# A change to a kernel

A Trainium2 kernel in Tile for eight cores. Each change is traced through the code before it is run; then its result is given, and at the end why.

## The inputs

From the reference program:

~~~python
D_MODEL = 1024
BATCH = 1
SEQ = 256
DEPTH = 2
N_HEADS = 4
HEAD_DIM = 64
V_DIM = 2 * HEAD_DIM
ATTN_QK = N_HEADS * 2 * HEAD_DIM
ATTN_V = N_HEADS * V_DIM
ROPE_THETA = 10000.0
Q_BLOCK = 128
CONV_CH = 512
CONV_K = 31
CONV_PAD = (CONV_K - 1) // 2
IN_SPLITS = (ATTN_QK, 2 * ATTN_QK, 2 * ATTN_QK + ATTN_V,
             2 * ATTN_QK + ATTN_V + 2 * CONV_CH)
IN_COLS = 2 * ATTN_QK + ATTN_V + 2 * CONV_CH + 2 * D_MODEL
D_FF = 2816
N_EXPERTS = 8
TOP_K = 2
D_EXPERT = 3584
N_DENSE = (DEPTH + 1) // 2
N_MOE = DEPTH // 2
PLE_DIM = 256
EPS = 1e-6
kernel_name = "hybrid_diffattn_conformer_moe_encoder"
_drawn_inputs = setup_float32
def setup_float32(seed: int = 0) -> dict:
    key = jax.random.key(0)
    ks = iter(jax.random.split(key, 40))
    def w(shape, fan_in):
        return jax.random.normal(next(ks), shape, jnp.float32) * (fan_in ** -0.5)
    def gain(shape):
        return 1.0 + 0.02 * jax.random.normal(next(ks), shape, jnp.float32)
    def bias(shape, scale=0.02):
        return scale * jax.random.normal(next(ks), shape, jnp.float32)
    return {
        "x": jax.random.normal(next(ks), (BATCH, SEQ, D_MODEL), jnp.float32),
        "p": jax.random.normal(next(ks), (DEPTH, BATCH, SEQ, PLE_DIM), jnp.float32),
        "g_mix": gain((DEPTH, D_MODEL)),
        "w_in": w((DEPTH, D_MODEL, IN_COLS), D_MODEL),
        "lam": 0.1 * jax.random.normal(next(ks), (DEPTH, 4, HEAD_DIM), jnp.float32),
        "g_subln": gain((DEPTH, V_DIM)),
        "w_attn_out": w((DEPTH, ATTN_V, D_MODEL), ATTN_V),
        "conv_w": w((DEPTH, CONV_K, CONV_CH), CONV_K),
        "conv_b": bias((DEPTH, CONV_CH)),
        "conv_ln_g": gain((DEPTH, CONV_CH)),
        "conv_ln_b": bias((DEPTH, CONV_CH)),
        "w_conv_out": w((DEPTH, CONV_CH, D_MODEL), CONV_CH),
        "w_o": w((DEPTH, D_MODEL, D_MODEL), D_MODEL),
        "g_ffn": gain((DEPTH, D_MODEL)),
        "w_ff_gu": w((N_DENSE, D_MODEL, 2 * D_FF), D_MODEL),
        "w_ff_down": w((N_DENSE, D_FF, D_MODEL), D_FF),
        "w_router": w((N_MOE, D_MODEL, N_EXPERTS), D_MODEL),
        "b_router": bias((N_MOE, N_EXPERTS), 0.01),
        "we_gu": w((N_MOE, N_EXPERTS, D_MODEL, 2 * D_EXPERT), D_MODEL),
        "we_down": w((N_MOE, N_EXPERTS, D_EXPERT, D_MODEL), D_EXPERT),
        "g_ple": gain((DEPTH, D_MODEL)),
        "w_ple_gate": w((DEPTH, D_MODEL, D_MODEL), D_MODEL),
        "w_ple_proj": w((DEPTH, PLE_DIM, D_MODEL), PLE_DIM),
        "g_final": gain((D_MODEL,)),
    }
def setup_float32(seed=0):
    import zlib
    import numpy as np
    out = dict(_drawn_inputs(seed))
    spreads = {}
    factors = {'g_subln': 12.343,
     'conv_ln_g': 5.968,
     'conv_ln_b': 13.487,
     'b_router': 39.6,
     'g_ple': 54.07,
     'g_final': 8.339,
     'g_ffn': 4.422}
    for name, (base, spread) in spreads.items():
        noise = np.random.default_rng([zlib.crc32(name.encode()), seed]).standard_normal(out[name].shape)
        drawn = base * np.exp(spread * noise) if base else spread * noise
        out[name] = __import__('jax').numpy.asarray(drawn.astype(out[name].dtype))
    for name, factor in factors.items():
        out[name] = (out[name] * factor).astype(out[name].dtype)
    return out
def setup_inputs():
    return {k: jnp.asarray(v).astype(jnp.bfloat16) for k, v in setup_float32(0).items()}
~~~

## The kernel

This version passes the check below. Parts that the changes do not touch are left out, as marked.

~~~python
import math
import numpy as np
import concourse.bass as bass
from concourse import mybir
F32, F16, BF, I32 = mybir.dt.float32, mybir.dt.float16, mybir.dt.bfloat16, mybir.dt.int32
AF, ALU, AX = mybir.ActivationFunctionType, mybir.AluOpType, mybir.AxisListType
RG = [list(range(8))]
EPS = 1e-6
KB = 1024
def input_shard_spec():
    A = ("core_a", "core_b", "hbm")
    return {
        "p": (None, None, A, None),
        "w_attn_out": (None, None, A),
        "w_conv_out": (None, None, A),
        "w_o": (None, A, None),
        "w_ff_down": (None, A, None),
        "we_gu": (None, ("core_a", "core_b"), None, None),
        "we_down": (None, ("core_a", "core_b"), "hbm", None),
        "conv_w": (None, None, ("core_a", "core_b")),
        "conv_b": (None, ("core_a", "core_b")),
    }
def _consts():
    ident = np.eye(128, dtype=np.float32)
    perm = np.zeros((128, 128), np.float32)
    for d in range(128):
        if d % 64 < 32:
            perm[d + 32, d] = -1.0
        else:
            perm[d - 32, d] = 1.0
    tri = np.triu(np.ones((128, 128), np.float32), 1)
# ... lines 32 to 37 left out
def kernel(tc, ins, outs):
# ... lines 39 to 49 left out
    with es:
# ... lines 51 to 57 left out
        def ps(shape, dt=F32, tag=None):
            if tag is None:
                tag = f"ps{bank[0] % bank[1]}"
                bank[0] += 1
            return pp.tile(shape, dt, name="ps", tag=tag)
        loads = []
        capk = [3000]
        def load(o, i):
# ... lines 66 to 72 left out
            if loads:
                tc.add_manual_dep(
# ... lines 75 to 81 left out
            for prev, nb in reversed(loads):
                tot += nb
                if tot > cap and prev is not ins_:
                    tc.add_manual_dep(
# ... lines 86 to 92 left out
        def mm(o, l, r, start=True, stop=True):
            return nc.tensor.matmul(o, lhsT=l, rhs=r, start=start, stop=stop)
        V, S, G = nc.vector, nc.scalar, nc.gpsimd
        def spin(n, dep):
            p0 = ps([128, 256])
            for j in range(n):
                mm(p0[0 : dep.shape[1]], dep, c16[:, 128:384] if dep.dtype == F16 else onesb2, j == 0, j == n - 1)
        def table(fn, dep):
            S.activation(warm[0:1, 0:1], dep, fn, scale=0.0)
        def rstd_from(s_, shape, bias, back=True):
            r = tp.tile(shape, F32, name="rt", tag="t")
            S.activation(r[:], s_, AF.Sqrt, bias=bias)
            if back:
                table(AF.Tanh, r[0:1, 0:1])
            y = tp.tile(shape, F32, name="ry", tag="t")
            V.reciprocal(y[:], r[:])
            return y
        x = ins["x"][0]
        x_sb = big.tile([128, 2, 1024], BF, name="x_sb", offset=64 * KB)
        c16 = cp.tile([128, 640], F16, name="c16")
        vrow = cp.tile([56, 128], BF, name="vrow")
        vrow2 = cp.tile([18, 128], BF, name="vrow2")
        warm = cp.tile([1, 8], F32, name="warm")
        V.memset(warm[:], 0.0)
        cwr = cp.tile([62, 128], BF, name="cwr")
        wrf = cp.tile([128, 8, 8], F32, name="wrf")
        lamr = big.tile([128, 512], BF, name="lamr", offset=74 * KB)
        gsr = cp.tile([128, 2, 128], BF, name="gsr")
        br = cp.tile([32, 8], BF, name="br")
        oh = cp.tile([128, 2, 8], F32, name="oh")
        prs = [wk.tile([32, 256], BF, name=f"pr{i}", tag=f"oo{i}") for i in range(2)]
        cs2 = cp.tile([128, 2, 384], F16, name="cs2")
        csv = cs_d.rearrange("p (t n) -> p t n", t=2)
        D = nc.sync.dma_start
# ... lines 127 to 133 left out
        def load_vecs_a():
            G.dma_start(out=vrow2[0:2, :], in_=ins["conv_b"][:, :])
            for nm, r0 in (("conv_ln_g", 2), ("conv_ln_b", 10)):
                G.dma_start(out=vrow2[r0 : r0 + 8, :], in_=ins[nm].rearrange("i (h p) -> (i h) p", p=128))
            G.dma_start(out=gsr[:].rearrange("p i e -> p (i e)"), in_=ins["g_subln"].rearrange("i e -> (i e)").partition_broadcast(128))
        def load_vecs_b():
            D(out=vrow[16:32, :], in_=ins["g_ffn"].rearrange("i (k p) -> (i k) p", p=128))
            D(out=vrow[32:48, :], in_=ins["g_ple"].rearrange("i (k p) -> (i k) p", p=128))
            D(out=vrow[48:56, :], in_=ins["g_final"].rearrange("(k p) -> k p", p=128))
            D(out=xo[:], in_=x[bass.ds(pid * 32, 32), :])
            for i in range(2):
                D(out=prs[i][:], in_=ins["p"][i, 0])
            D(out=br[:], in_=ins["b_router"][0].partition_broadcast(32))
            for e in range(2):
                D(out=oh[:, e, :], in_=oh_d[bass.ds(head * 2 + e, 1), :].rearrange("a e -> (a e)").partition_broadcast(128))
        xo = cp.tile([32, 1024], BF, name="xo", tag="row2k")
        W = [dict(), dict()]
        def pump(q, kb=None, gate=None):
            done = 0
            while kb is None or done < kb:
                nxt = next(q, None)
                if nxt is None:
                    return
                ins_ = load(*nxt)
                if gate is not None:
                    tc.add_manual_dep(
                        ins_.ins,
                        gate.ins.name,
                        mybir.DependencyInfo(mybir.DependencyClass.Sync, mybir.DependencyReason.DATA),
                        reason="gate",
                    )
                    gate = None
                done += loads[-1][1] // KB
        def chain(*gs):
            for g in gs:
                yield from g
        def load_mixer(i):
# ... lines 171 to 179 left out
            ):
                t = big.tile([128, 8, n], BF, name=f"{nm}{i}", offset=o)
                o += 16 * n
                c0 = 0
                for off, c in subs:
                    for k in range(0, 8, 4 if i else 8):
                        k1 = k + (4 if i else 8)
                        yield t[:, k:k1, c0 : c0 + c], win[:, k:k1, bass.ds(off, c)]
                    c0 += c
# ... lines 189 to 193 left out
            t = big.tile([128, 4, 128], BF, name=f"ao{i}", offset=o)
# ... lines 195 to 197 left out
            t = big.tile([128, 4, 128], BF, name=f"co{i}", offset=o)
# ... lines 199 to 201 left out
            t = big.tile([128, 1024], BF, name=f"wo{i}", offset=o)
            yield t[:], ins["w_o"][i]
            w["wo"] = t
        def load_ple(i, o):
            t = big.tile([128, 8, 1024], BF, name=f"plg{i}", offset=o)
            W[i]["plg"] = t
            v = ins["w_ple_gate"][i].rearrange("(k p) c -> p k c", p=128)
            for k in range(8):
                yield t[:, k, :], v[:, k, :]
            t = big.tile([128, 2, 1024], BF, name=f"plp{i}", offset=o + 16 * KB)
            for k in range(2):
                yield t[:, k, :], ins["w_ple_proj"][i, k * 128 : k * 128 + 128, :]
            W[i]["plp"] = t
# ... lines 215 to 217 left out
        fgu = big.tile([128, 8, 2, 352], BF, name="fgu", offset=100 * KB)
# ... lines 219 to 222 left out
        fdn = big.tile([128, 3, 1024], BF, name="fdn", offset=94 * KB)
# ... lines 224 to 227 left out
        E = [dict(gu=[], dn=[]) for _ in range(2)]
        base, dbase = (0, 84 * KB), (56 * KB, 28 * KB)
        def load_gu(e, c):
            t = big.tile([128, 8, 2, 256], BF, name=f"gu{e}_{c}", offset=base[e] + c * 8 * KB)
            E[e]["gu"].append(t)
            v = ins["we_gu"][0, e].rearrange("(k p) c -> p k c", p=128)
            for s in range(2):
                for k in range(0, 8, 4):
                    yield (
                        t[:, k : k + 4, s, :],
                        v[:, k : k + 4, bass.ds(qb * 1792 + s * 3584 + c * 256, 256)],
                    )
        def load_dn(e, c):
            t = big.tile([128, 2, 1024], BF, name=f"dn{e}_{c}", offset=dbase[e] + c * 4 * KB)
            E[e]["dn"].append(t)
            for k in range(2):
                r = c * 256 + k * 128
                yield t[:, k, :], ins["we_down"][0, e, r : r + 128, :]
        hT = [
            big.tile([128, 8, 8, 32], F16, name="hT0", offset=88 * KB),
            cp.tile([128, 8, 8, 32], F16, name="hT1", tag="hT1"),
        ]
        def xprep(fill):
            ssq = []
            for j in range(2):
                t = wk.tile([128, 1], F32, name=f"ssq{j}")
                junk = big.tile([128, 1024], F16, name=f"junk{j}", offset=(70 + 2 * j) * KB)
                if j:
# ... lines 256 to 258 left out
                    )
                else:
                    S.activation(junk[:], x_sb[:, j, :], AF.Square, scale=1.0 / 32, accum_out=t[:])
                ssq.append(t)
# ... lines 263 to 265 left out
            for j in range(2):
                rst = wk.tile([128, 1], F32, name=f"rst{j}")
                V.reciprocal(rst[:], ssq[j][:])
                dg = big.tile([128, 2, 128], F16, name=f"dg{j}", offset=68 * KB + j * 512)
# ... lines 270 to 279 left out
        def xevac(q):
            j, kk, p0 = xpp[q]
            V.tensor_tensor(
                hT[0][:, 4 * j : 4 * j + 4, kk * 4 : kk * 4 + 4, :].rearrange("p r k i -> p k r i"),
                p0[:].rearrange("p k (r i) -> p k r i", r=4),
                gmix(0)[:, kk * 4 : kk * 4 + 4].unsqueeze(2).unsqueeze(3).to_broadcast([128, 4, 4, 32]),
                ALU.mult,
            )
# ... lines 288 to 291 left out
        idb = cp.tile([128, 128], BF, name="idb")
        onesh = cp.tile([128, 2, 128], F16, name="onesh")
        onesb = cp.tile([128, 128], BF, name="onesb")
        onesf = cp.tile([128, 128], F32, name="onesf")
        onesl = cp.tile([128, 128], BF, name="onesl")
        onesb2 = onesb[:].unsqueeze(1).to_broadcast([128, 2, 128])
        epsc = cp.tile([128, 1], F32, name="epsc")
        V.memset(epsc[:], EPS)
        epsc2 = cp.tile([128, 1], F32, name="epsc2")
# ... lines 301 to 311 left out
        vec = cp.tile([128, 58], F32, name="vec")
        gfin = vec[:, 48:56]
        cw = cp.tile([128, 62], F32, name="cw")
        gsb = cp.tile([128, 2, 128], F32, name="gsb")
        lnh = cp.tile([128, 16], F32, name="lnh")
        lamp = big.tile([128, 4, 64], F32, name="lamp", offset=75 * KB)
        lams = cp.tile([128, 4], F32, name="lams")
        nlam = cp.tile([128, 2], F32, name="nlam")
        pT = cp.tile([128, 2, 2, 32], BF, name="pT")
        xT = cp.tile([128, 8, 32], F32, name="xT")
        def make_diag(i):
            diag = sp.tile([128, 32, 128], BF, name=f"diag{i}", offset=0)
            G.tensor_tensor(
                diag[:, 0:31, :],
                idb[:].unsqueeze(1).to_broadcast([128, 31, 128]),
                cw[:, i * 31 : i * 31 + 31].unsqueeze(2).to_broadcast([128, 31, 128]),
                ALU.mult,
            )
            return diag
        ET = mybir.EngineType
# ... lines 332 to 354 left out
        def late_vecs():
            p0 = ps([128, 18], BF)
            nc.tensor.transpose(p0[:], vrow2[:], idb[0:18, 0:18])
            V.tensor_copy(vec[:, 56:58], p0[:, 0:2])
            V.tensor_scalar(lnh[:], p0[:, 2:18], 0.5, None, ALU.mult)
# ... lines 360 to 375 left out
        def norm_begin(g, sq, xg, p0):
            def post(h):
                S.activation(hv(sq, h), hv(xT, h), AF.Square)
                V.tensor_tensor(hv(xg, h), hv(xT, h), gb(g, h), ALU.mult)
                for k in range(4 * h, 4 * h + 4):
                    mm(p0[:], onesb[:], sq[:, k, :], k == 0, k == 7)
            return post
        def norm_tiles():
            return (
                tp.tile([128, 8, 32], BF, name="nsq", tag="t"),
                tp.tile([128, 8, 32], F32, name="nxg", tag="t"),
                ps([128, 32]),
            )
        def norm_end(sq, xg, p0, d, n_spin):
            spin(4, sq[:, 0:4, :].rearrange("p k i -> p (k i)"))
            r = rstd_from(p0[:], [128, 32], epsc[:])
            g_ = V.tensor_tensor(d[:], xg[:], r[:].unsqueeze(1).to_broadcast([128, 8, 32]), ALU.mult)
            spin(n_spin, d[:, 0:4, :].rearrange("p k i -> p (k i)"))
            return g_
        def mixer(i, cc, B, sems, late=lambda: None, late2=lambda: None, feed=lambda *a: None):
# ... lines 396 to 403 left out
            qk = big.tile([128, 384], F16, name=f"qk{i}", offset=146432)
# ... lines 405 to 412 left out
            t1 = big.tile([128, 384], F32, name=f"t1{i}", offset=143360)
            t2 = big.tile([128, 384], F32, name=f"t2{i}", offset=144896)
            qkr = big.tile([128, 384], F16, name=f"qkr{i}", offset=147200)
            zp = wk.tile([128, 208], F16, name="zp", tag="zp")
            V.memset(zp[:], 0.0)
            sg = tp.tile([128, 160], F32, name="sg", tag="t")
# ... lines 419 to 445 left out
            nmx = wk.tile([128, 2], F32, name="nmx", tag="nmx")
            pe = big.tile([128, 2, 256], F32, name=f"pe{i}", offset=148 * KB)
            sm = wk.tile([128, 2], F32, name="sm", tag="sm")
# ... lines 449 to 457 left out
            vt = big.tile([128, 256], F16, name=f"vt{i}", offset=143360)
# ... lines 459 to 462 left out
            v_sb = wk.tile([128, 2, 128], F16, name="v_sb", tag="v_sb")
# ... lines 464 to 468 left out
            rc = wk.tile([128, 1], F32, name="rc", tag="rc")
            V.reciprocal(rc[:], sm[:, 1:2])
            es_ = wk.tile([128, 1], F32, name="es", tag="es")
            V.scalar_tensor_tensor(es_[:], sm[:, 0:1], EPS, sm[:, 0:1], ALU.mult, ALU.mult)
            V.scalar_tensor_tensor(rc[:], rc[:], nlam[:, i : i + 1], sm[:, 0:1], ALU.mult, ALU.mult)
            a = wk.tile([128, 256], F16, name="a", tag="a")
# ... lines 475 to 479 left out
            cn = wk.tile([128, 4, 32], F32, name="cn", tag="cn")
            V.tensor_tensor(cn[:], cvw, bc(pmu[:]), ALU.subtract)
            aT = wk.tile([128, 2, 128], F16, name="aT", tag="aT")
            V.tensor_copy(aT[:], pat[:])
            csq = tp.tile([128, 4, 32], BF, name="csq", tag="t")
# ... lines 485 to 491 left out
            osq = tp.tile([128, 128], BF, name="osq", tag="t")
            oss = wk.tile([128, 1], F32, name="oss", tag="oss")
            S.activation(osq[:], po[:], AF.Square, scale=128.0**-0.5, accum_out=oss[:])
            rt = wk.tile([128, 1], F32, name="so", tag="so")
            S.activation(rt[:], oss[:], AF.Sqrt, bias=es_[:])
            ro = wk.tile([128, 1], F32, name="ro", tag="ro")
# ... lines 498 to 500 left out
            on = wk.tile([128, 128], F16, name="on", tag="on")
# ... lines 502 to 507 left out
            ct = wk.tile([128, 4, 32], F32, name="ct", tag="ct")
# ... lines 509 to 517 left out
            for s in range(2):
# ... lines 519 to 521 left out
                t = tp.tile([128, 256], F32, name="sgt", tag="t")
                ins_ = S.activation(t[:], pgt[:], AF.Tanh, scale=0.5)
                tc.add_manual_dep(
# ... lines 525 to 540 left out
            for q in range(4):
# ... lines 542 to 547 left out
                if q < 2:
                    S.activation(dst, src, AF.Copy, scale=0.5)
                else:
                    g_ = V.tensor_scalar(dst, src, 0.5, None, ALU.mult)
            feed(3, g_)
            spin(9, B["y"][:, 0:128])
            reduce_parts(cc, pt, B["yr"], sems[3:5])
        def halves():
            return [wk.tile([128, 8, 4, 32], F16, name=f"part_{h}", tag=f"part{h}") for h in range(2)]
        def reduce_parts(cc, pt, rr, sems):
            table(AF.Sqrt, pt[0][0:1, 0, 3, 0:1])
            incs = []
            for h in range(2):
                incs.append(
                    cc.remote_dma_broadcast_einops(
                        rr[:, h], pt[h][:], remote_sem=sems[h], rearrange="R p S k i -> S p R k i"
                    )
                )
            for h in range(2):
                cc.wait_inc(sems[h], incs[h], acquire=[rr[:, h]])
        def mixer_bufs(i):
            B = {}
            B["or"] = big.tile([128, 8, 128], F16, name=f"or{i}", offset=130 * KB)
            B["zr"] = big.tile([128, 8, 4, 32], F16, name=f"zr{i}", offset=132 * KB)
            B["yr"] = big.tile([128, 2, 8, 4, 32], F16, name=f"yr{i}", offset=134 * KB)
            B["cvr"] = cp.tile([128, 4, 2, 32], F16, name=f"cvr{i}", tag="Bcvr")
            B["cv"] = cp.tile([128, 2, 4, 32], F16, name=f"cv{i}", tag="Bcv")
            B["z"] = cp.tile([128, 4, 32], F16, name=f"z{i}", tag="Bz")
            B["o"] = cp.tile([128, 128], F16, name=f"o{i}", tag="Bo")
            B["y"] = cp.tile([128, 256], F16, name=f"y{i}", tag="By")
            return B
        def outs_of(B):
            return [B[k][:] for k in ("or", "zr", "yr", "cvr")]
        hv = lambda t, h: t[:, 4 * h : 4 * h + 4, :]
        gb = lambda g, h: g[:, 4 * h : 4 * h + 4].unsqueeze(2).to_broadcast([128, 4, 32])
        def fold(rr, post):
            for h in range(2):
                p0 = ps([128, 4, 32])
                for r in range(8):
                    mm(p0[:], idf, rr[:, h, r], r == 0, r == 7)
                V.tensor_tensor(hv(xT, h), hv(xT, h), p0[:], ALU.add)
                post(h)
        def ple(i, rr, post2):
            w = W[i]
            ppw = ps([128, 8, 32])
            def proj():
                for m in range(8):
                    for k in range(2):
                        mm(ppw[:, m, :], w["plp"][:, k, m * 128 : m * 128 + 128], pT[:, i, k, :], k == 0, k == 1)
            if i == 0:
                proj()
            hp = wk.tile([128, 8, 32], F16, name="hp", tag="hp")
            sq = tp.tile([128, 8, 32], BF, name="nsq", tag="t")
            p0 = ps([128, 32])
            p1 = [ps([128, 4, 32]), ps([128, 4, 32])]
            th = [tp.tile([128, 4, 32], F32, name="pth", tag="t") for h in range(2)]
            tg = [tp.tile([128, 4, 32], F32, name="ptg", tag="t") for h in range(2)]
            def post(h):
                S.activation(hv(sq, h), hv(xT, h), AF.Square)
                V.scalar_tensor_tensor(hv(hp, h), hv(xT, h), 1.0 / 16, gb(gple(i), h), ALU.mult, ALU.mult)
            with tc.manual_schedule(engines={ET.PE, ET.DVE, ET.Activation}):
                fold(rr, post)
                for k in range(4):
                    mm(p0[:], onesb[:], sq[:, k, :], k == 0, False)
                for h in range(2):
                    for m in range(8):
                        for k in range(4 * h, 4 * h + 4):
                            mm(
                                p1[m // 4][:, m % 4, :],
                                w["plg"][:, k, m * 128 : m * 128 + 128],
                                hp[:, k, :],
                                k == 0 and m % 4 == 0,
                                k == 7 and m % 4 == 3,
                            )
                    if h == 0:
                        for k in range(4, 8):
                            mm(p0[:], onesb[:], sq[:, k, :], False, k == 7)
                r = rstd_from(p0[:], [128, 32], epsc[:], False)
                if i:
                    proj()
                spin(12, hp[:, 4:8, :].rearrange("p k i -> p (k i)"))
                for h in range(2):
                    V.tensor_tensor(th[h][:], p1[h][:], r[:].unsqueeze(1).to_broadcast([128, 4, 32]), ALU.mult)
                    S.activation(th[h][:], th[h][:], AF.Tanh, scale=8.0)
                for h in range(2):
                    V.scalar_tensor_tensor(tg[h][:], th[h][:], 1.0, hv(ppw, h), ALU.add, ALU.mult)
                for h in range(2):
                    V.scalar_tensor_tensor(hv(xT, h), tg[h][:], 0.5, hv(xT, h), ALU.mult, ALU.add)
                post2()
        B0 = mixer_bufs(0)
        hf = big.tile([128, 8, 8, 32], F16, name="hf", offset=84 * KB)
        rr0 = big.tile([128, 2, 8, 4, 32], F16, name="rr0", offset=60 * KB)
        hs = cp.tile([128, 8, 32], F16, name="hs", tag="hs")
        hs1 = cp.tile([128, 8, 32], F16, name="hs1", tag="hs")
        with tc.collective(replica_groups=RG, shared_outs=outs_of(B0) + [hf[:], rr0[:], hT[1][:]], sems=9) as cc:
            sm_ = cc.sems
            mixer(
                0,
                cc,
                B0,
                sm_,
                late=late_vecs,
                late2=late_prep,
                feed=lambda n, g: pump(q_ple, (0, 0, 1100, 1300)[n], g),
            )
            nt = norm_tiles()
            fold(B0["yr"], norm_begin(gffn(0), *nt))
            g_ = norm_end(*nt, hs, 13)
            pump(q_ple, None, g_)
            pump(q_gu0, 2900, g_)
            inc = cc.remote_dma_broadcast_einops(hf[:], hs[:], remote_sem=sm_[5], repeat="R p k i -> S p R k i")
            cc.wait_inc(sm_[5], inc, acquire=[hf[:]])
            act = wk.tile([128, 3, 256], F16, name="fact", tag="fact")
            for f, n in ((0, 128), (1, 128), (2, 96)):
                pgu = []
                for s in range(2):
                    p0 = ps([128, 256])
                    for k in range(8):
                        mm(p0[0:n], fgu[:, k, s, f * 128 : f * 128 + n], hf[:, :, k, :], k == 0, k == 7)
                    pgu.append(p0)
                th = tp.tile([128, 256], F32, name="fth", tag="t")
                S.activation(th[0:n], pgu[0][0:n], AF.Tanh, scale=0.5)
                V.scalar_tensor_tensor(th[0:n], th[0:n], 1.0, pgu[0][0:n], ALU.add, ALU.mult)
                V.scalar_tensor_tensor(act[0:n, f, :], th[0:n], 0.5, pgu[1][0:n], ALU.mult, ALU.mult)
            pt = halves()
            for m in range(8):
                p0 = ps([128, 256])
                for f, n in ((0, 128), (1, 128), (2, 96)):
                    mm(p0[:], fdn[0:n, f, m * 128 : m * 128 + 128], act[0:n, f, :], f == 0, f == 2)
                g_ = (V.tensor_copy if m // 4 else S.copy)(
                    pt[m // 4][:, :, m % 4, :], p0[:].rearrange("p (s i) -> p s i", s=8)
                )
            pump(q_m1, 3100, g_)
            reduce_parts(cc, pt, rr0, sm_[6:8])
            nt = norm_tiles()
            def post0():
                sq, xg, pn = nt
                for h in range(2):
                    V.tensor_tensor(hv(sq, h), hv(xT, h), hv(xT, h), ALU.mult)
                V.tensor_tensor(xg[:], xT[:], gmix(1).unsqueeze(2).to_broadcast([128, 8, 32]), ALU.mult)
                for k in range(8):
                    mm(pn[:], onesb[:], sq[:, k, :], k == 0, k == 7)
            ple(0, rr0, post0)
            g_ = norm_end(*nt, hs1, 13)
            pump(q_m1, None, g_)
            pump(q_gu0, 1400, g_)
            inc = cc.remote_dma_broadcast_einops(hT[1][:], hs1[:], remote_sem=sm_[8], repeat="R p k i -> S p R k i")
            cc.wait_inc(sm_[8], inc, acquire=[hT[1][:]])
        diag[1] = make_diag(1)
        B1 = mixer_bufs(1)
        htk = cp.tile([128, 2, 1024], F16, name="htk")
        LG = cp.tile([128, 2, 8], F32, name="LG")
        hsf = cp.tile([128, 8, 32], F32, name="hsf")
        hs2 = cp.tile([128, 8, 32], F16, name="hs2", tag="hs")
        hto = cp.tile([32, 1024], F16, name="hto", tag="row2k")
        lgo = cp.tile([32, 8], F32, name="lgo")
        with tc.collective(replica_groups=RG, shared_outs=outs_of(B1) + [htk[:], LG[:]], sems=7) as cc:
            sm_ = cc.sems
            mixer(1, cc, B1, sm_, feed=lambda n, g: pump(q_gu0, (0, 900, 1200, 1100)[n], g))
            sq = tp.tile([128, 8, 32], BF, name="nsq", tag="t")
            pn, pl = ps([32, 1]), ps([32, 8])
            def post(h):
                S.activation(hv(sq, h), hv(xT, h), AF.Square)
                V.tensor_tensor(hv(hsf, h), hv(xT, h), gb(gffn(1), h), ALU.mult)
                for k in range(4 * h, 4 * h + 4):
                    mm(pn[:], sq[:, k, :], onesb[:, 0:1], k == 0, k == 7)
                for k in range(4 * h, 4 * h + 4):
                    mm(pl[:], hsf[:, k, :], wrf[:, k, :], k == 0, k == 7)
            fold(B1["yr"], post)
            rn = wk.tile([32, 1], F32, name="rn1")
            S.activation(rn[:], pn[:], AF.Sqrt, bias=epsc[0:32, :])
            V.tensor_scalar(hs2[:], hsf[:], 1.0 / 16, None, ALU.mult)
            rf = wk.tile([32, 1], F32, name="rf1")
            V.reciprocal(rf[:], rn[:])
            V.scalar_tensor_tensor(lgo[:], pl[:], rf[:], br[:], ALU.mult, ALU.add)
            rg = wk.tile([32, 1], F32, name="rg1")
            V.tensor_scalar(rg[:], rf[:], 16.0, None, ALU.mult)
            inc = cc.remote_dma_broadcast_einops(
                LG[:], lgo[:], remote_sem=sm_[5], repeat="R (a b) f -> S (R a) b f", sizes={"b": 2}
            )
            cc.wait_inc(sm_[5], inc, acquire=[LG[:]])
            p0, p1 = ps([32, 512], F16), ps([32, 512], F16)
            for k in range(8):
                nc.tensor.transpose((p1 if k // 4 else p0)[:, k % 4 * 128 : k % 4 * 128 + 128], hs2[:, k, :], idf)
            S.activation(hto[:, 0:512], p0[:], AF.Copy, scale=rg[:])
            table(AF.Tanh, hto[0:1, 0:1])
            g_ = V.tensor_scalar(hto[:, 512:1024], p1[:], rg[:], None, ALU.mult)
            capk[0] = 2200
            pump(q_gu0, None, g_)
            pump(chain(*(load_gu(1, c) for c in range(7))), None, g_)
            spin(8, hs2[:, 0:4, :].rearrange("p k i -> p (k i)"))
            inc = cc.remote_dma_broadcast_einops(
                htk[:], hto[:], remote_sem=sm_[6], repeat="R (a b) f -> S (R a) b f", sizes={"b": 2}
            )
            cc.wait_inc(sm_[6], inc, acquire=[htk[:]])
        mx8 = wk.tile([128, 2, 8], F32, name="mx8")
        lo = wk.tile([128, 2, 2], F32, name="lo")
        tmp8 = wk.tile([128, 2, 2, 8], F32, name="tmp8")
        V.tensor_tensor(
            tmp8[:],
            LG[:].unsqueeze(2).to_broadcast([128, 2, 2, 8]),
            oh[:].unsqueeze(1).to_broadcast([128, 2, 2, 8]),
            ALU.mult,
        )
        for b in range(2):
            V.max(out=mx8[:, b, :], in_=LG[:, b, :])
        V.tensor_reduce(lo[:], tmp8[:], AX.X, ALU.add)
        v1, v2 = mx8[:, :, 0], mx8[:, :, 1]
        mk16 = wk.tile([128, 2, 2], F16, name="mk16")
        V.tensor_tensor(mk16[:], lo[:], v2.unsqueeze(2).to_broadcast([128, 2, 2]), ALU.is_ge)
        msk = wk.tile([128, 2, 2], F32, name="msk")
        V.tensor_tensor(msk[:], lo[:], v2.unsqueeze(2).to_broadcast([128, 2, 2]), ALU.is_ge)
        pcn = ps([1, 2])
        for b in range(2):
            mm(pcn[:], onesh[:, 1, 0:1], mk16[:, b, :], b == 0, b == 1)
        pps = ps([128, 2, 2])
        mm(pps[:, 0, :], tri, mk16[:, 0, :])
        mm(pps[:, 1, :], tri, mk16[:, 1, :], True, False)
        mm(pps[:, 1, :], onesh[:, 0, :], mk16[:, 0, :], False, True)
        spin(6, mk16[:, 0, :])
        ccf = wk.tile([1, 2], F32, name="ccf")
        V.tensor_scalar(ccf[:], pcn[:], 1.0 / 16, -17.0 / 32, ALU.max, ALU.add)
        cci = wk.tile([1, 2], I32, name="cci")
        V.tensor_copy(cci[:], ccf[:])
        pos = wk.tile([128, 2, 2], F32, name="pos")
        V.tensor_copy(pos[:], pps[:])
        ENG = (mybir.EngineType.PE, mybir.EngineType.Activation, mybir.EngineType.DVE)
        cls = []
        for e in range(2):
            v = nc.values_load(cci[0:1, e : e + 1], engines=ENG, min_val=0, max_val=15)
            cls.append({g: v for g in ENG})
        sel = [[None] * 2 for _ in range(2)]
        for e in range(2):
            for b in range(2):
                t = wk.tile([128, 256], F16, name=f"sel{e}{b}")
                s_op = V.tensor_scalar(t[:], iota, pos[:, b, e : e + 1], msk[:, b, e : e + 1], ALU.is_equal, ALU.mult)
                sel[e][b] = t
        def after_sel(op):
            tc.add_manual_dep(
                op.ins,
                s_op.ins.name,
                mybir.DependencyInfo(mybir.DependencyClass.NoSync, mybir.DependencyReason.SCHED_ONLY),
                reason="order",
            )
        dd = wk.tile([128, 2], F32, name="dd")
        after_sel(V.tensor_tensor(dd[:], v2, v1, ALU.subtract))
        S.activation(dd[:], dd[:], AF.Exp)
        wt = wk.tile([128, 2, 2], F32, name="wt")
        after_sel(V.tensor_tensor(wt[:], lo[:], v1.unsqueeze(2).to_broadcast([128, 2, 2]), ALU.subtract))
        S.activation(wt[:], wt[:], AF.Exp)
        V.tensor_scalar(dd[:], dd[:], 1.0, None, ALU.add)
        V.reciprocal(dd[:], dd[:])
        V.tensor_tensor(wt[:], wt[:], dd[:].unsqueeze(2).to_broadcast([128, 2, 2]), ALU.mult)
        V.tensor_tensor(wt[:], wt[:], msk[:], ALU.mult)
        bank[1] = 4
        ysb = [big.tile([128, 2, 512], F16, name=f"ysb{h}", offset=(147 + 2 * h) * KB) for h in range(2)]
        for h in range(2):
            after_sel(V.memset(ysb[h][:], 0.0))
        xgs = [
            cp.tile([128, 8, 256], F16, name="xg0", tag="hT1"),
            sp.tile([128, 8, 256], F16, name="xg1", offset=4 * KB),
        ]
        swTs = [wk.tile([128, 2, 2, 128], F16, name=f"swT{e}") for e in range(2)]
        selw = [[wk.tile([128, 256], F16, name=f"selw{e}{b}", tag=("a", "aT", "v_sb", "selw")[2 * e + b]) for b in range(2)] for e in range(2)]
        def scatter_weights(e):
            for b in range(2):
                p0 = ps([128, 2, 128], F16)
                for st in range(2):
                    nc.tensor.transpose(p0[:, st, :], selw[e][b][:, st * 128 : st * 128 + 128], idf)
                S.copy(swTs[e][:, :, b, :], p0[:])
        def gather(e):
            for k in range(0, 8, 2):
                p0 = ps([128, 2, 256])
                for j in range(2):
                    for b in range(2):
                        mm(p0[:, j, :], htk[:, b, (k + j) * 128 : (k + j) * 128 + 128], sel[e][b][:], b == 0, b == 1)
                (S.copy if k % 4 else V.tensor_copy)(xgs[e][:, k : k + 2, :], p0[:])
        def expert(e, N):
            xg = xgs[e]
            NS = (N + 127) // 128
            gu, dn = E[e]["gu"], E[e]["dn"]
            act = big.tile([128, 14, N], F16, name=f"eact{e}_{N}", offset=140 * KB)
            B = min(7, 256 // N)
            for f in range(0, 14, B):
                nb = min(B, 14 - f)
                p0 = ps([128, 2, nb, N])
                for j in range(nb):
                    for s in range(2):
                        for k in range(8):
                            c = (f + j) % 2 * 128
                            mm(p0[:, s, j, :], gu[(f + j) // 2][:, k, s, c : c + 128], xg[:, k, 0:N], k == 0, k == 7)
                th = tp.tile([128, nb, N], F32, name="eth", tag="t")
                S.activation(th[:], p0[:, 0], AF.Tanh, scale=0.5)
                V.scalar_tensor_tensor(th[:], th[:], 1.0, p0[:, 0], ALU.add, ALU.mult)
                V.scalar_tensor_tensor(act[:, f : f + nb, :], th[:], 0.5, p0[:, 1], ALU.mult, ALU.mult)
                if f == 0:
                    scatter_weights(e)
                    if e == 0:
                        gather(1)
            rows = [min(128, N - st * 128) for st in range(NS)]
            if N % 128 in (0, 96, 112):
                po = [[ps([r, 512]) for hh in range(2)] for r in rows]
                for f in range(14):
                    for st in range(NS):
                        for hh in range(2):
                            mm(
                                po[st][hh][:],
                                act[:, f, st * 128 : st * 128 + rows[st]],
                                dn[f // 2][:, f % 2, hh * 512 : hh * 512 + 512],
                                f == 0,
                                f == 13,
                            )
                for st in range(NS):
                    for hh in range(2):
                        (S.copy if hh else V.tensor_copy)(
                            ysb[hh][0 : rows[st], st, :], po[st][hh][:]
                        )
                if e:
                    table(AF.Sqrt, ysb[0][0:1, NS - 1, 0:1])
                    scatter(e, 0, NS, rows)
                    scatter(e, 1, NS, rows)
            else:
                yT = [sp.tile([128, 4, N], F16, name=f"yT{e}_{N}_{h}", offset=h * 2 * KB) for h in range(2)]
                po = [ps([128, 2, N]) for q in range(4)]
                f1 = 10 if N > 128 else 12
                def down(f, m):
                    mm(
                        po[m // 2][:, m % 2, :],
                        dn[f // 2][:, f % 2, m * 128 : m * 128 + 128],
                        act[:, f, :],
                        f == 0 and m % 2 == 0,
                        f == 13 and m % 2 == 1,
                    )
                def turn(hh):
                    for st in range(NS):
                        p0 = ps([rows[st], 512], F16)
                        for m in range(4):
                            nc.tensor.transpose(
                                p0[:, m * 128 : m * 128 + 128], yT[hh][:, m, st * 128 : st * 128 + rows[st]], idf
                            )
                        (S.copy if st else V.tensor_copy)(ysb[hh][0 : rows[st], st, :], p0[:])
                for f in range(f1):
                    for m in range(8):
                        down(f, m)
                for q in range(4):
                    for f in range(f1, 14):
                        for j in range(2):
                            down(f, 2 * q + j)
                    (S.copy if q % 2 else V.tensor_copy)(yT[q // 2][:, q % 2 * 2 : q % 2 * 2 + 2, :], po[q][:])
                    if q == 2:
                        turn(0)
                if e:
                    scatter(e, 0, NS, rows)
                turn(1)
                if e:
                    table(AF.Sqrt, ysb[1][0:1, NS - 1, 0:1])
                    scatter(e, 1, NS, rows)
        def scatter(e, h, NS, rows):
            for m in range(4 * h, 4 * h + 4):
                for st in range(NS):
                    mm(
                        yacc[m // 2][:, m % 2, :],
                        ysb[h][0 : rows[st], st, m % 4 * 128 : m % 4 * 128 + 128],
                        swTs[e][0 : rows[st], st, :, :],
                        e == 0 and st == 0 and m % 2 == 0,
                        e == 1 and st == NS - 1 and m % 2 == 1,
                    )
                for j in (m - 1, m) if e and m % 2 else ():
                    (S.copy if h else V.tensor_copy)(
                        pt[h][:, :, j % 4, :].rearrange("p s (a b) -> p b s a", b=2),
                        yacc[j // 2][:, j % 2, :].rearrange("p (b s a) -> p b s a", b=2, s=8),
                    )
        gather(0)
        for e in range(2):
            for b in range(2):
                V.tensor_scalar(selw[e][b][:], sel[e][b][:], wt[:, b, e : e + 1], None, ALU.mult)
        yacc = [ps([128, 2, 256], tag=f"ps{4 + j}") for j in range(4)]
        for c in tc.Switch(cls[0], 16):
            expert(0, 16 * (c + 1))
        pump(chain(*(load_dn(1, c) for c in range(7)), load_ple(1, 0)))
        for h in range(2):
            scatter(0, h, 2, (128, 128))
        pt = halves()
        for c in tc.Switch(cls[1], 16):
            expert(1, 16 * (c + 1))
        bank[1] = 8
        rr1 = big.tile([128, 2, 8, 4, 32], F16, name="rr1", offset=20 * KB)
        og = big.tile([128, 2, 2, 512], BF, name="og", offset=24 * KB)
        oo = [wk.tile([32, 512], BF, name=f"oo{h}", tag=f"oo{h}") for h in range(2)]
        hfin = cp.tile([128, 8, 32], F16, name="hfin")
        with tc.collective(replica_groups=RG, shared_outs=[rr1[:], og[:]], sems=4) as cc:
            sm_ = cc.sems
            reduce_parts(cc, pt, rr1, sm_[0:2])
            sq = tp.tile([128, 8, 32], BF, name="nsq", tag="t")
            pn = ps([32, 1])
            pf = [ps([32, 512], F16), ps([32, 512], F16)]
            def post2():
                for h in range(2):
                    V.tensor_tensor(hv(sq, h), hv(xT, h), hv(xT, h), ALU.mult)
                for h in range(2):
                    V.scalar_tensor_tensor(hv(hfin, h), hv(xT, h), 1.0 / 16, gb(gfin, h), ALU.mult, ALU.mult)
                for k in range(8):
                    mm(pn[:], sq[:, k, :], onesb[:, 0:1], k == 0, k == 7)
                for k in range(8):
                    nc.tensor.transpose(pf[k // 4][:, k % 4 * 128 : k % 4 * 128 + 128], hfin[:, k, :], idf)
            ple(1, rr1, post2)
            rn = wk.tile([32, 1], F32, name="rn")
            S.activation(rn[:], pn[:], AF.Sqrt, scale=1.0 / 256, bias=epsc2[0:32, :])
            rf = wk.tile([32, 1], F32, name="rf")
            V.reciprocal(rf[:], rn[:])
            V.tensor_scalar(oo[1][:], pf[1][:], rf[:], None, ALU.mult)
            S.activation(oo[0][:], pf[0][:], AF.Copy, scale=rf[:])
            incs = []
            for h in range(2):
                incs.append(
                    cc.remote_dma_broadcast_einops(
                        og[:, h], oo[h][:], remote_sem=sm_[2 + h], repeat="R (a b) f -> S (R a) b f", sizes={"b": 2}
                    )
                )
            for h in range(2):
                cc.wait_inc(sm_[2 + h], incs[h], acquire=[og[:, h]])
        for h in range(2):
            (nc.scalar if h else nc.sync).dma_start(
                out=out[0].rearrange("(p b) (h f) -> p h b f", b=2, h=2)[:, h], in_=og[:, h]
            )
~~~

## The check

Each version is built for the chip and then run in the instruction-level simulator with its race detector on. The run must end, and the outputs must be finite and agree with the reference within bounds. A version can fail by a data race, a semaphore race, a deadlock, NaN or inf, wrong values, a read of memory that it has not written, or a refusal by the build. The simulator fills memory that was never written with NaN and refuses most reads of bytes that still belong to an earlier tile. Tile gives a tile its slot at its first write; tiles of one tag take their slots in the order in which the code first writes them, while other ready work may be reordered; a deadlock over slots is found when the kernel is built.

## Change 1, to the kernel above

~~~diff
--- before.py
+++ after.py
@@ -801,8 +801,6 @@
         V.tensor_tensor(wt[:], wt[:], msk[:], ALU.mult)
         bank[1] = 4
         ysb = [big.tile([128, 2, 512], F16, name=f"ysb{h}", offset=(147 + 2 * h) * KB) for h in range(2)]
-        for h in range(2):
-            after_sel(V.memset(ysb[h][:], 0.0))
         xgs = [
             cp.tile([128, 8, 256], F16, name="xg0", tag="hT1"),
             sp.tile([128, 8, 256], F16, name="xg1", offset=4 * KB),
@@ -840,10 +838,8 @@
                 S.activation(th[:], p0[:, 0], AF.Tanh, scale=0.5)
                 V.scalar_tensor_tensor(th[:], th[:], 1.0, p0[:, 0], ALU.add, ALU.mult)
                 V.scalar_tensor_tensor(act[:, f : f + nb, :], th[:], 0.5, p0[:, 1], ALU.mult, ALU.mult)
-                if f == 0:
+                if f == (0 if B == 7 else 3 * B):
                     scatter_weights(e)
-                    if e == 0:
-                        gather(1)
             rows = [min(128, N - st * 128) for st in range(NS)]
             if N % 128 in (0, 96, 112):
                 po = [[ps([r, 512]) for hh in range(2)] for r in rows]
@@ -864,8 +860,8 @@
                         )
                 if e:
                     table(AF.Sqrt, ysb[0][0:1, NS - 1, 0:1])
-                    scatter(e, 0, NS, rows)
-                    scatter(e, 1, NS, rows)
+                scatter(e, 0, NS, rows)
+                scatter(e, 1, NS, rows)
             else:
                 yT = [sp.tile([128, 4, N], F16, name=f"yT{e}_{N}_{h}", offset=h * 2 * KB) for h in range(2)]
                 po = [ps([128, 2, N]) for q in range(4)]
@@ -894,14 +890,12 @@
                         for j in range(2):
                             down(f, 2 * q + j)
                     (S.copy if q % 2 else V.tensor_copy)(yT[q // 2][:, q % 2 * 2 : q % 2 * 2 + 2, :], po[q][:])
-                    if q == 2:
-                        turn(0)
-                if e:
-                    scatter(e, 0, NS, rows)
+                turn(0)
                 turn(1)
                 if e:
                     table(AF.Sqrt, ysb[1][0:1, NS - 1, 0:1])
-                    scatter(e, 1, NS, rows)
+                scatter(e, 0, NS, rows)
+                scatter(e, 1, NS, rows)
         def scatter(e, h, NS, rows):
             for m in range(4 * h, 4 * h + 4):
                 for st in range(NS):
@@ -925,8 +919,7 @@
         for c in tc.Switch(cls[0], 16):
             expert(0, 16 * (c + 1))
         pump(chain(*(load_dn(1, c) for c in range(7)), load_ple(1, 0)))
-        for h in range(2):
-            scatter(0, h, 2, (128, 128))
+        gather(1)
         pt = halves()
         for c in tc.Switch(cls[1], 16):
             expert(1, 16 * (c + 1))
~~~

### Trace

1. The hunks, in order.
 - Hunk 1 removes `after_sel(V.memset(ysb[h][:], 0.0))` for both `ysb` tiles (big, 147 to 151 KB).
 - Hunk 2 moves `scatter_weights(e)` from `f == 0` to `f == (0 if B == 7 else 3 * B)`, and drops `gather(1)` from expert 0. It touches `swTs[e]`, `selw`, `htk`, `sel[1]`, `ps` tiles and `xgs[1]`.
 - Hunk 3 lets both `scatter` calls of the direct path run for e = 0 as well (`yacc`, tags ps4 to ps7).
 - Hunk 4 puts `turn(0)` after the q loop, and both scatters after `turn(1)`, for both experts.
 - Hunk 5 replaces the full-size `scatter(0, h, 2, (128, 128))` after the first Switch by `gather(1)`.

2. Hunk 1: does anything read rows of `ysb` that nothing writes? The removed scatter read all 128 rows of both `st`, so it needed zeros. Scatter now reads `ysb[h][0 : rows[st], st, ...]` with st < NS.
 - Direct path: `ysb[hh][0 : rows[st], st, :]` is written for every st and hh.
 - Other path: `turn(hh)` writes the same range for every st.
 - For N = 144, NS = 2 and rows = [128, 16]; writes and reads cover the same rows. `table` reads row 0 of st = NS-1, which is also written.
 The memset is not missed.

3. First writes of `ysb` now fall inside the Switch. Do the bytes collide? `eact` starts at 140 KB and needs 14 * 256 * 2 = 7168 bytes at most, so it ends at exactly 147 KB. `pe1` at 148 KB had its last use in the mixer, before the routing; a dependency on an old tile is Tile's to order. `swTs` was already first written inside a Switch and read after it in the passing code, so the pattern builds. No overlap is found.

4. Hunk 2, run for every class, with `B = min(7, 256 // N)` and f in `range(0, 14, B)`:
 - N = 16: 256 // 16 = 16, B = 7, trigger f = 0, trips 0 and 7. Hit.
 - N = 32: 8, B = 7, trigger 0. Hit.
 - N = 48: 256 // 48 = 5, B = 5, trigger f = 15, trips 0, 5, 10. Never hit.
 - N = 64: B = 4, trigger 12, trips 0, 4, 8, 12. Hit on the last trip.
 - N = 80: B = 3, trigger 9, trips 0, 3, 6, 9, 12. Hit.
 - N = 96, 112, 128: B = 2, trigger 6. Hit.
 - N = 144 to 256: B = 1, trigger 3. Hit.
 So the arm for N = 48 contains no `scatter_weights(e)` at all, for either expert.

5. What does that arm then read? N = 48 fails `N % 128 in (0, 96, 112)`, so it takes the `yT` path and ends in `scatter(e, 0, NS, rows)` with NS = 1, rows = [48]. Its matmul takes `swTs[e][0 : rows[st], st, :, :]` as moving operand. The only writer of `swTs` is `S.copy(swTs[e][:, :, b, :], p0[:])` in `scatter_weights`. `swT0` and `swT1` are wk tiles with names of their own and no shared tag, so no other printed tile writes those bytes. Other arms hold writers, which gives the tile its slot at the build, but only one arm runs on a core. In the N = 48 arm the operand is whatever the simulator put in unwritten memory, namely NaN.

6. Where does it go? The matmul sums NaN products into `yacc`, the e = 1 scatter evacuates `yacc` into `pt`, `reduce_parts` sends `pt`, and `fold` adds it to `xT`. The output would not be finite on the receiving cores. For e = 0 the NaN also survives the later accumulation by expert 1, which adds to it.

7. Is the arm reachable? `ccf` is max(pcn, 1/16) - 17/32, rounded by the copy to I32. The value of `onesh[:, 1]` is set in left-out lines; the constant 1/16 suggests counts scaled by 1/16. Then a count of 48 gives 3 - 0.531 = 2.469 and a count of 33 gives 1.531; with rounding to nearest both are class 2, hence N = 48. Expert counts from 33 to 48 select the arm. With 256 tokens, TOP_K = 2 and 8 experts the mean is 64. `w_router` logits carry the gain 4.422, and the residual stream contains parts shared by all tokens (attention averages scaled by `g_subln` 12.343, `conv_ln_b` scaled by 13.487). Counts should therefore scatter by some tens around 64, so a count in that window among eight experts is likely but cannot be derived from the text.

8. Hunk 3, PSUM bits. For e = 0, `e == 0 and st == 0 and m % 2 == 0` sets start on the first matmul into each `yacc` bank, such as m = 0 in `yacc[0]`; m = 1 then has no start and finds its columns' bits clear. By the Trainium skill on PSUM, start clears the bits of the whole bank in the written quadrants, and a later matmul overwrites where the bit is clear and adds where it is set. With NS = 2, st = 1 adds. m = 2 begins `yacc[1]`. No start follows in the same bank, because e = 1 never sets it. The groups hold. For e = 0 the tuple of columns to evacuate is empty, so `pt` is not used there.

9. Hunk 4, slots ps0 to ps3. `po` takes four tags. Each is evacuated by a copy at the end of its q trip, and `turn(0)` now starts after q = 3. Two turns need at most 2 * 2 = 4 tiles, each read by its own copy. `scatter_weights` takes two tiles, both read by `S.copy`. No cycle over slots arises.

10. Hunk 5. `gather(1)` writes `xgs[1]` at sp 4 to 8 KB before the second Switch reads it; `yT` uses sp 0 to 4 KB. It reads `htk` and `sel[1]`, both still live, and its four `ps` tiles are evacuated by V or S. `yacc` sits in ps4 to ps7, apart from them. `pump` of `load_dn(1)` keeps its place. Nothing fails there.

11. Weighing. The single fault is the arm for N = 48, where 3 * B = 15 lies outside range(0, 14, 5) and the scatter multiplies by unwritten weights. It is certain if some expert gets 33 to 48 tokens, and absent otherwise; everything else closes. The forecast is NaN reaching the expert accumulation, with a pass remaining possible if the drawn counts avoid the window.

Verdict before the run: it produces NaN or inf (chance of passing: 40 in 100).

### Result

The version read memory that it had not written, or went out of bounds.

~~~text
concourse.bass_interp.WorkerFailure: Worker process crashed during simulation: 3 (exit code 1), 4 (exit code 1)
Worker 3 raised RuntimeError: Attempt to read data for sbuf tensor swT0_1520 (id: 218) accessed memory that's uninitialized
(The other workers' errors are in this exception's `raised`, and on stderr.)
~~~

## Trying a fix

Steps 4 and 5 found it: `swT0_1520` in worker 3's message is `swTs[0]`, unwritten in the arm for N = 48, where B = 5 puts the trigger at 15. This repair names a trip that exists; f = 0 serves every B above 4.

~~~diff
--- before.py
+++ after.py
@@ -839,5 +839,5 @@
                 V.scalar_tensor_tensor(th[:], th[:], 1.0, p0[:, 0], ALU.add, ALU.mult)
                 V.scalar_tensor_tensor(act[:, f : f + nb, :], th[:], 0.5, p0[:, 1], ALU.mult, ALU.mult)
-                if f == (0 if B == 7 else 3 * B):
+                if f == (0 if B > 4 else 3 * B):
                     scatter_weights(e)
             rows = [min(128, N - st * 128) for st in range(NS)]
~~~

B takes only 7, 5, 4, 3, 2 and 1. The triggers become 0, 0, 12, 9, 6 and 3, all of them trips, so each arm writes `swTs[e]` once before its scatters. N = 48 regains the place the passing kernel used, with two more `ps` tiles, both evacuated. The remaining risk is a hidden fault in the first writes of `ysb` and `yacc` inside the Switch, or in the moved `gather(1)`; their row, bank and byte counts close, so a pass is likely. Chance of passing: 88 in 100.

The patched version passed the check.

That every arm now writes `swTs[e]` before its scatters follows from the list of trips, since a run enters only the arms that its token counts select. The run shows that the arms it met, the one of worker 3 among them, pass together with the moved `gather(1)` and the first writes of `ysb` and `yacc` inside the Switch; no run tested those hunks alone, and the patched version was not run on a chip. The patch cures the fault. It gives up the later call at N = 48 alone; f = 10, that arm's last trip, would have kept it.

## Why change 1 failed

The rule is the check's own: a matmul's read of operand bytes never written is refused. It decides the case because a Switch runs one arm, and a write in another arm fills nothing for it. Before the change `if f == 0:` protected these lines, since every `range(0, 14, B)` begins at 0. By the code a chip would also be harmed: the expert's output would be weighted with whatever those bytes held (not run).

The trace in hindsight. The cause was found, but the failure named was not the one met: the run stopped at the read itself. Step 4 decided it by listing the trips for N = 48.

Step 6's "The matmul sums NaN products into `yacc`" and "The output would not be finite" are false for this check: the matmul's read of `swT0` is refused, so no product reaches `yacc`. Step 5 is right that the bytes were never written, but it does not ask whether the check lets them be read. Step 11's "NaN reaching the expert accumulation" falls with them.

Step 7 rested on left-out lines for `onesh` and on a guess about token counts. The result settles that worker 3 at least met the arm, for expert 0, since every other arm writes all of `swT0` first. Worker 4's error text is not printed. The closures in steps 2, 3, 8, 9 and 10 fit the patched version, which keeps those edits.

To carry over. When a write moves from the first trip of a loop to a computed trip, list the trips for every shape that selects the step size, and check that each arm still reaches the write before its read; where no earlier write fills those bytes and a matmul reads them as an operand, a missed one is refused as a read of unwritten memory once that arm runs.
